# A change to a kernel

A Trainium2 kernel in raw Bass. Each change is traced through the code before it is run; then its result is given, and at the end why.

## The inputs

From the reference program:

~~~python
D_MODEL = 1024
BATCH = 1
SEQ = 1024
DEPTH = 1
N_META = 16
WINDOW = 128
BLOCK = 128
PREFIX = BLOCK
PAD_FRONT = PREFIX - N_META
ATT_HEADS = 8
ATT_KV_HEADS = 2
ATT_HEAD_DIM = 64
ATT_GROUP = ATT_HEADS // ATT_KV_HEADS
ATT_Q = ATT_HEADS * ATT_HEAD_DIM
ATT_KV = ATT_KV_HEADS * ATT_HEAD_DIM
DN_HEADS = 4
DN_HEAD_DIM = 128
DN_W = DN_HEADS * DN_HEAD_DIM
DN_CHUNK = 64
CONV_WIDTH = 4
D_FF = -(-8 * D_MODEL // (3 * 256)) * 256
RMS_EPS = 1e-6
IN_SIZES = (ATT_Q, ATT_KV, ATT_KV, DN_W, DN_W, DN_W, DN_W, DN_HEADS, DN_HEADS, D_MODEL, D_MODEL)
IN_WIDTH = ATT_Q + 2 * ATT_KV + 4 * DN_W + 2 * DN_HEADS + 2 * D_MODEL
kernel_name = "hybrid_swa_sink_gated_deltanet_parallel"
_drawn_inputs = setup_inputs
def setup_inputs(seed: int = 0) -> dict:
    key = jax.random.key(seed)
    ks = jax.random.split(key, 20)
    f32 = jnp.float32
    nrm = lambda k, shape, scale: jax.random.normal(k, shape, f32) * scale
    gain = lambda k, shape: 1.0 + 0.02 * jax.random.normal(k, shape, f32)
    dt = jnp.exp(jax.random.uniform(ks[5], (DEPTH, DN_HEADS), f32, jnp.log(1e-3), jnp.log(1e-1)))
    return {
        "x": nrm(ks[0], (BATCH, SEQ, D_MODEL), 1.0),
        "meta_tokens": nrm(ks[1], (N_META, D_MODEL), 1.0),
        "w_in": nrm(ks[2], (DEPTH, D_MODEL, IN_WIDTH), D_MODEL ** -0.5),
        "b_in": nrm(ks[3], (DEPTH, IN_WIDTH), 0.02),
        "conv_w": nrm(ks[4], (DEPTH, CONV_WIDTH, 3 * DN_W), CONV_WIDTH ** -0.5),
        "a_log": jnp.log(jax.random.uniform(ks[6], (DEPTH, DN_HEADS), f32, 1.0, 16.0)),
        "dt_bias": dt + jnp.log(-jnp.expm1(-dt)),
        "dn_norm_w": gain(ks[7], (DEPTH, DN_HEAD_DIM)),
        "att_sinks": nrm(ks[8], (DEPTH, ATT_HEADS), 1.0),
        "w_att_out": nrm(ks[9], (DEPTH, ATT_Q, D_MODEL), ATT_Q ** -0.5),
        "w_dn_out": nrm(ks[10], (DEPTH, DN_W, D_MODEL), DN_W ** -0.5),
        "w_out": nrm(ks[11], (DEPTH, D_MODEL, D_MODEL), D_MODEL ** -0.5),
        "norm_mix_pre": gain(ks[12], (DEPTH, D_MODEL)),
        "norm_mix_post": gain(ks[13], (DEPTH, D_MODEL)),
        "norm_ffn_pre": gain(ks[14], (DEPTH, D_MODEL)),
        "norm_ffn_post": gain(ks[15], (DEPTH, D_MODEL)),
        "w_ffn_in": nrm(ks[16], (DEPTH, D_MODEL, 2 * D_FF), D_MODEL ** -0.5),
        "w_ffn_out": nrm(ks[17], (DEPTH, D_FF, D_MODEL), D_FF ** -0.5),
    }
def setup_inputs(seed=0):
    import zlib
    import numpy as np
    out = dict(_drawn_inputs(seed))
    spreads = {}
    factors = {'dn_norm_w': 3.496,
     'att_sinks': 8.0,
     'norm_mix_post': 3.344,
     'norm_ffn_pre': 3.471,
     'norm_ffn_post': 4.973}
    for name, (base, spread) in spreads.items():
        noise = np.random.default_rng([zlib.crc32(name.encode()), seed]).standard_normal(out[name].shape)
        drawn = base * np.exp(spread * noise) if base else spread * noise
        out[name] = __import__('jax').numpy.asarray(drawn.astype(out[name].dtype))
    for name, factor in factors.items():
        out[name] = (out[name] * factor).astype(out[name].dtype)
    return out
~~~

## The kernel

This version passes the check below. Parts that the changes do not touch are left out, as marked.

~~~python
import concourse.bass as bass
from concourse import mybir
import numpy as np
F32 = mybir.dt.float32
F32R = mybir.dt.float32r
ACT = mybir.ActivationFunctionType
ALU = mybir.AluOpType
AX = mybir.AxisListType
P = 128
D = 1024
KT = D // P
TOK = 1024
NT = TOK // P
META = 16
LW = META + TOK
HALF = 512
THIRD = 352
LAST = LW - 2 * THIRD
FF = 2816
EPS = 1e-6
NEG = -1.0e30
DH = 4
HD = 64
# ... lines 24 to 29 stand in the diff
DELTA_OPS = [("KS", 0), ("P1", 1), ("DnT", 2), ("D2", 0), ("D2T", 1), ("VN", 2), ("D4", 0), ("D4T", 1), ("M2", 2),
             ("dS", 0), ("D8", 1), ("P2", 2), ("M3", 0), ("M4", 1), ("B", 2), ("BT", 0), ("gam", 1),
             ("B2", 2), ("B2T", 0), ("Ninv", 1), ("W2", 2), ("oT", 0), ("KK", 1), ("B4", 2), ("KQ", 0),
             ("W3", 2), ("vT", 0), ("TT", 2), ("kT", 0)]
SCAN = ["KS", "VN", "P1", "dS", "P2", "oT"]
FRONT = ["gam", "KK", "KQ", "vT", "kT"]
META_OPS = ["gam", "KK", "vT", "kT", "DnT", "D2", "D2T", "D4", "D4T", "M2", "D8", "M3", "M4", "VN", "dS"]
ATT_OPS = ["S00", "S01", "O0", "S10", "S11", "O1"]
def lane_of(op):
    return dict(DELTA_OPS)[op]
def ops_in(step, lane):
    every = [o for o, l in DELTA_OPS if l == lane]
    front = [o for o in every if o in FRONT]
    scan = [o for o in every if o in SCAN]
# ... lines 44 to 50 stand in the diff
    lane = lane_of(op)
    if isinstance(c, int):
        order = [o for step in range(NT + 2) for o in ops_in(step, lane)]
        return order.index((op, c)) + 1
    step = c + (op in SCAN) - (op in FRONT)
    every = [o for o, l in DELTA_OPS if l == lane]
    done = len(ops_in(0, lane)) + len(ops_in(1, lane))
    return (step - 2) * len(every) + (done + every.index(op) + 1)
def att_filled(op, c):
    return (c - 1) * len(ATT_OPS) + (ATT_OPS.index(op) + 2)
def build(nc, x, meta, w_in, b_in, conv_w, a_log, dt_bias, dn_norm_w, att_sinks, w_att, w_dn, w_out,
          n_pre, n_post, f_pre, f_post, w_fi, w_fo, out):
    qkv_d = nc.dram_tensor("qkv_scratch", [12, P, LW], F32, kind="Internal").ap()
    gate_d = nc.dram_tensor("gate_scratch", [16, P, TOK], F32, kind="Internal").ap()
    x2_d = nc.dram_tensor("x2_scratch", [8, P, TOK], F32, kind="Internal").ap()
# ... lines 66 to 76 left out
        def take(name, shape, dt=F32):
            n = 4 * int(np.prod(shape[1:]))
            t = at(name, shape, dt, cur[0])
            cur[0] += (n + 31) // 32 * 32
            assert cur[0] <= start + size, (name, cur[0] - start, size)
            return t
# ... lines 83 to 94 left out
    params = keep("params", [P, P])
# ... lines 96 to 108 left out
    small = keep("small", [P, 96])
# ... lines 110 to 117 left out
    take = region(R0, R1 - R0)
    h_hi = take("h_hi", [P, KT, LW], F32R)
    h_lo = take("h_lo", [P, KT, LW], F32R)
    take = region(R1, R2 - R1)
# ... lines 122 to 133 left out
    take = region(R2, R3 - R2)
# ... lines 135 to 138 left out
    take = region(R3, end - R3)
    xsq = take("x_square", [P, 2, D])
    take = region(R2 - 4 * NT * D, 4 * NT * D)
    xin = take("x_in", [P, NT, D])
    take = region(R2, R3 - R2)
    rawc = take("conv_in", [P, 2, 3 + LW])
    cv = take("conv_sum", [P, 2, LW])
    cs = take("stored", [P, 2, LW])
    take = region(R3, end - R3)
    sqc = take("qk_squares", [P, 2, LW])
# ... lines 149 to 155 stand in the diff
                 B4="X5", D4T="X6", M1="X7", M3="X7", W1="X7", W3="X7", M2="X8", M4="X8", W2="X8")
# ... lines 157 to 163 stand in the diff
    take = region(R0, R1 - R0)
    y_hi = take("y_hi", [P, KT, TOK], F32R)
    y_lo = take("y_lo", [P, KT, TOK], F32R)
    take = region(R1, R2 - R1)
    m_hi = take("m_hi", [P, KT, TOK], F32R)
    m_lo = take("m_lo", [P, KT, TOK], F32R)
    take = region(R2, R3 - R2)
    gin = take("gates_in", [P, 2, 2, TOK])
    mt = take("merge_parts", [P, 2, TOK])
    take = region(R2, R3 - R2)
    oT = take("o_T", [P, KT, TOK])
    take = region(R3, end - R3)
    sqt = take("square", [P, 2, TOK])
    rb = take("rms_bc", [P, TOK])
    acc = at("square_sum", [P, TOK], F32, R0 + 4 * KT * TOK)
    take = region(R0, R1 - R0)
    xtok = take("x_tokens", [P, NT, D])
    take = region(R1, R2 - R1)
    f_hi = take("f_hi", [P, KT, TOK], F32R)
    f_lo = take("f_lo", [P, KT, TOK], F32R)
    take = region(R0, R1 - R0)
    u_hi = take("u_hi", [P, KT, TOK], F32R)
    u_lo = take("u_lo", [P, KT, TOK], F32R)
    take = region(R2, R3 - R2)
    facc = take("ffn_sum", [P, KT, TOK])
    take = region(R3, end - R3)
    sg = take("silu_gate", [P, TOK])
    up = take("hidden", [P, TOK])
    take = region(R1, R2 - R1)
    x2b = take("x2_back", [P, KT, TOK])
# ... lines 194 to 196 left out
    def sem(name):
        return nc.alloc_semaphore(name)
    raw_in = [sem("raw_in0"), sem("raw_in1")]
    w_hi, w_lo = sem("w_hi"), sem("w_lo")
    mm_done = sem("mm_done")
    evac = [sem("evac0"), sem("evac1")]
    x_in = [sem("x_in0"), sem("x_in1")]
    x_sum, x_rs, x_nrm, x_tr, x_wt, x_hi, x_lo = (sem("x_sum"), sem("x_rs"), sem("x_nrm"), sem("x_tr"), sem("x_wt"),
                                                  sem("x_hi"), sem("x_lo"))
    par_in, par_tr, par_ok, wd_in, wd_h, wd_l = (sem("par_in"), sem("par_tr"), sem("par_ok"), sem("wd_in"),
                                                 sem("wd_h"), sem("wd_l"))
    consts, bc_in = sem("consts"), sem("bc_in")
    conv_in, conv_ok, silu_ok = sem("conv_in"), sem("conv_ok"), sem("silu_ok")
    dz_ok, gz_ok = sem("dz_ok"), sem("gz_ok")
    stored = [sem("stored0"), sem("stored1")]
    dab_cp, dab_tr = sem("dab_cp"), sem("dab_tr")
    dab_mm, dab_add, dab_act, dab_g, cum_mm, cols_ok = (sem("dab_mm"), sem("dab_add"), sem("dab_act"), sem("dab_g"),
                                                        sem("cum_mm"), sem("cols_ok"))
    full = [sem("lane0_full"), sem("lane1_full"), sem("lane2_full")]
    free = [sem("lane0_read"), sem("lane1_read"), sem("lane2_read")]
    s_full, s_free, p_full, p_free = sem("score_full"), sem("score_read"), sem("probT_full"), sem("probT_read")
    qkv_in = [sem("qkv_in0"), sem("qkv_in1")]
    qk_sq, qk_sum, norm_ok, col_ok = sem("qk_sq"), sem("qk_sum"), sem("norm_ok"), sem("col_ok")
    sq_ok, rr_ok, a1_ok, a2_ok, dt_ok, dl_ok, dlb_ok, de_ok, m1_ok, w1_ok, dn_ok = (
        sem("sq_ok"), sem("rr_ok"), sem("a1_ok"), sem("a2_ok"), sem("dt_ok"), sem("dl_ok"), sem("dlb_ok"),
        sem("de_ok"), sem("m1_ok"), sem("w1_ok"), sem("dn_ok"))
    o_ok, osq_ok, ored_ok, of_ok, on_ok = sem("o_ok"), sem("osq_ok"), sem("ored_ok"), sem("of_ok"), sem("on_ok")
    win_ok, sc_ok, nm_ok, ex_ok, rec_ok, pr_ok = (sem("win_ok"), sem("sc_ok"), sem("nm_ok"), sem("ex_ok"),
                                                  sem("rec_ok"), sem("pr_ok"))
    pcopy = sem("pcopy")
    y_h, y_l, gate_in = sem("y_h"), sem("y_l"), [sem("gate_in0"), sem("gate_in1")]
    mrg, m_h, m_l = sem("mrg"), sem("m_h"), sem("m_l")
    o_sq, o_sum, xt_in = sem("o_sq"), sem("o_sum"), sem("xt_in")
    n_mm, n_add, n_pow, n_dg, n_bc, n_rb = (sem("n_mm"), sem("n_add"), sem("n_pow"), sem("n_dg"), sem("n_bc"),
                                            sem("n_rb"))
    xt_ps, x2_ok, x2_st, fw, f_h, f_l = (sem("xt_ps"), sem("x2_ok"), sem("x2_st"), sem("fw"), sem("f_h"),
                                         sem("f_l"))
# ... lines 234 to 241 stand in the diff
        if isinstance(value, int) and value <= 0:
            return
        eng.wait_ge(s, value)
    def settle(eng):
        eng.wait_ge(consts, 1)
    def steps(eng, first, last, body, peel=0):
        for n in range(first, first + peel):
            body(n, n // 2, n % 2)
        s = first + peel
        if s == last:
            return
        assert (last - s) % 2 == 0
        if last - s == 2:
            for n in (s, s + 1):
                body(n, n // 2, n % 2)
            return
        with eng.Fori(0, (last - s) // 2) as i:
            for u in (0, 1):
                body(i * 2 + (s + u), i + (s + u) // 2, (s + u) % 2)
# ... lines 261 to 267 left out
    def banks(b, n=2):
        return ps[:, b:b + n, :].rearrange("p a b -> p (a b)")
    def split_hi(n1, m1, u1):
        wait(nc.scalar, raw_in[u1], (m1 + 1) * 48)
        wait(nc.scalar, mm_done, n1 - 1)
        nc.scalar.activation(whi[:, u1], raw[:, u1], ACT.Copy).then_inc(w_hi, 1)
    def split_lo(n1, m1, u1):
        wait(nc.vector, w_hi, n1 + 1)
        nc.vector.tensor_tensor(wlo[:, u1], raw[:, u1], whi[:, u1].bitcast(F32), ALU.subtract).then_inc(w_lo, 1)
    def after(n, m, u):
        return (n + 1, m + u, 1 - u)
    def dense(n, m, u, hi, lo, c0, nk=KT, meta_cols=False, ks=None, bank=0, arrive=None):
        if ks is None:
            wait(nc.tensor, w_lo, n + 1)
            wait(nc.tensor, evac[u], m)
            ks = list(range(nk))
        groups = [(4 * u + bank + b, c0 + b * HALF, HALF) for b in range(2)]
        if meta_cols:
            groups = [(4 * u + b, b * THIRD, (THIRD, THIRD, LAST)[b]) for b in range(3)]
        def chunk(k, b, c, w):
            for i, (a, mv) in enumerate(((whi, hi), (whi, lo), (wlo, hi))):
                last = MM(ps[:, b, 0:w], a[:, u, k, :], mv[:, k, c:c + w],
                          start=(k == ks[0] and i == 0), stop=(k == ks[-1] and i == 2))
            return last
        if arrive:
            for k in ks:
                arrive(k)
                for b, c, w in groups:
                    last = chunk(k, b, c, w)
        else:
            for b, c, w in groups:
                for k in ks:
                    last = chunk(k, b, c, w)
        return last
# ... lines 302 to 304 left out
    def _(sp):
# ... lines 306 to 310 left out
        for dst, cnt, src in ((GRP, 18, b_in[K0:DAB0]), (R_BG, 16, b_in[G0:G0 + 2048]), (R_PRE, 8, n_pre),
                              (R_POST, 8, n_post), (R_FPRE, 8, f_pre), (R_FPOST, 8, f_post), (R_DNW, 1, dn_norm_w),
                              (R_CONV, 48, conv_w.rearrange("k c -> (k c)"))):
            sp.dma_start(prow[dst:dst + cnt, :], src.rearrange("(t p) -> t p", p=P)).then_inc(par_in, 16)
        def load(n, m, u, pieces):
            wait(sp, w_lo, n - 1)
            for dst, src in pieces:
                sp.dma_start(dst, src).then_inc(raw_in[u], 48 // len(pieces))
# ... lines 319 to 322 left out
        def q_w2(n, m, u):
            j = n - N_Q
            wait(sp, w_lo, n - 1)
# ... lines 326 to 333 left out
        def merge_w(n, m, u):
            wait(sp, w_lo, n - 1)
            c = (n - N_MERGE) * P
            for g in range(2):
                src = w_att[g * GRP * HD:(g + 1) * GRP * HD, bass.ds(c, P)].rearrange("(j p) c -> p j c", p=HD)
                sp.dma_start(raw[g * HD:(g + 1) * HD, u, 0:4, :], src).then_inc(raw_in[u], 16)
# ... lines 340 to 350 left out
        for dst, src in ((dab_b, b_in[DAB0:DAB0 + 8]), (dtb, dt_bias), (alog, a_log), (sink, att_sinks)):
            sp.dma_start(dst[:], src.rearrange("(a c) -> a c", a=1).to_broadcast([P, src.shape[0]])).then_inc(bc_in, 16)
# ... lines 353 to 380 left out
        steps(sp, N_G + 2, N_MERGE, g_step)
        g_step(N_MERGE, N_MERGE // 2, 0)
        g_step(N_MERGE + 1, N_MERGE // 2, 1)
        sp.wait_ge(mm_done, N_MERGE)
# ... lines 385 to 387 left out
        def chunk_load(c, m, u):
            if isinstance(c, int) and c == 2:
                sp.wait_ge(full[lane_of("dS")], filled("dS", 0))
            elif not (isinstance(c, int) and c == 1):
                wait(sp, full[lane_of("P1")], filled("P1", c - 2))
            sp.dma_start(qkv[:, u], qkv_d[:, :, bass.ds((c - 1) * P + META, P)].rearrange("t p c -> p t c")
                         ).then_inc(qkv_in[u], 16)
# ... lines 395 to 402 stand in the diff
            for g in range(2):
                sp.dma_start(gin[:, u, g, :], gate_d[bass.ds(j + 8 * g, 1)].rearrange("a p c -> p (a c)")
                             ).then_inc(gate_in[u], 16)
        gates_load(N_MERGE, N_MERGE // 2, 0)
        gates_load(N_MERGE + 1, N_MERGE // 2, 1)
# ... lines 408 to 410 left out
        steps(sp, N_MERGE + 2, N_OUT, merge_step)
        out_w(N_OUT, N_OUT // 2, 0)
        out_w(N_OUT + 1, N_OUT // 2, 1)
        sp.wait_ge(mm_done, N_OUT)
        sp.dma_start(xtok[:], x.rearrange("(t p) d -> p t d", p=P)).then_inc(xt_in, 16)
        steps(sp, N_OUT + 2, N_FF, out_w)
# ... lines 417 to 425 left out
        n0 = N_FF
        for gi, sz in enumerate(FF_GROUPS):
            in_w, out_w2 = ffn_weights(n0, sum(FF_GROUPS[:gi]), sz)
            if gi == 0:
# ... lines 430 to 432 left out
                sp.dma_start(x2_d.rearrange("t p c -> p t c"), oT[:]).then_inc(x2_st, 16)
# ... lines 434 to 439 left out
        sp.wait_ge(mm_done, n0 - KT)
        sp.dma_start(x2b[:], x2_d.rearrange("t p c -> p t c")).then_inc(x2_back, 16)
# ... lines 442 to 447 left out
    def _(pool):
# ... lines 449 to 542 left out
        def lower(c, L=P):
            pool.wait_ge(dn_ok, c + 1)
            g.tensor_tensor(buf["En"][0:L, :, 0:L], buf["t1"][0:L, :, 0:L], buf["Dn"][0:L, :, 0:L],
                            ALU.subtract).then_inc(de_ok, 1)
        def plus_one(dst, src, c, signal, L=P):
            pool.wait_ge(free[lane_of(src)], filled(src, c))
            g.tensor_tensor(buf[dst][0:L, :, 0:L], buf[src][0:L, :, 0:L],
                            ident[0:L, 0:L].unsqueeze(1).to_broadcast([L, DH, L]), ALU.add).then_inc(signal, 1)
        def out_norm(c, u):
# ... lines 552 to 560 left out
            g.tensor_tensor(buf["on"][:], buf["op"][:], OF.unsqueeze(2).to_broadcast([P, DH, P]),
                            ALU.mult).then_inc(on_ok, 1)
        def windows(c, u, first=False):
            if not first:
                pool.wait_ge(s_full, att_filled("O1", c - 2))
# ... lines 566 to 568 left out
        def probs(c, i):
            pool.wait_ge(rec_ok, (c - 1) * 4 + (i + 1))
            pb = prob[:, i % 2]
            g.tensor_tensor(pb, pb, small[:, 56 + 2 * (i % 2):58 + 2 * (i % 2)].unsqueeze(2)
                            .to_broadcast([P, 2, META + 2 * P]), ALU.mult).then_inc(pr_ok, 1)
# ... lines 574 to 596 left out
        pool.wait_ge(s_free, 1)
# ... lines 598 to 602 left out
        def merge_add(n, m, u):
            pool.wait_ge(evac[u], m + 1)
            wait(pool, m_l, n - N_MERGE)
            g.tensor_tensor(mt[:, 0, :], mt[:, 0, :], mt[:, 1, :], ALU.add).then_inc(mrg, 1)
        steps(pool, N_MERGE, N_OUT, merge_add, peel=2)
        def sum_squares(base, acc):
            pool.wait_ge(o_sq, base + 2)
            g.tensor_tensor(acc[:], sqt[:, 0, :], sqt[:, 1, :], ALU.add).then_inc(o_sum, 2)
            for k in range(2, KT - 1):
                g.drain()
                pool.wait_ge(o_sq, base + k + 1)
                g.tensor_tensor(acc[:], acc[:], sqt[:, k % 2, :], ALU.add).then_inc(o_sum, 1)
        sum_squares(0, acc)
        sum_squares(KT, acc)
        n0 = N_FF
        done = 0
        for sz in FF_GROUPS:
            def hidden_lo(j, m, u, done=done, n0=n0):
                pool.wait_ge(u_h, j + (done + 1))
                g.tensor_tensor(u_lo[:, bass.ds(j, 1), :].rearrange("p a c -> p (a c)"), up[:],
                                u_hi[:, bass.ds(j, 1), :].rearrange("p a c -> p (a c)").bitcast(F32),
                                ALU.subtract).then_inc(u_l, 1)
            steps(pool, 0, sz, hidden_lo)
# ... lines 626 to 631 stand in the diff
        def x_square(t, m, u):
            act.wait_ge(x_in[u], (m + 1) * 16)
            if not (isinstance(t, int) and t < 2):
                act.wait_ge(x_rs, t - 1)
            if isinstance(t, int) and t == 0:
                src, w = xmeta[:], META
            else:
                src, w = xin[:, bass.ds(t - 1, 1), :].rearrange("p a c -> p (a c)"), P
            settle(act)
            a.activation(xsq[0:w, u, :], src, ACT.Square, accum_out=small[0:w, u:u + 1]).then_inc(x_sum, 1)
        def x_high(t, u, c, w=P):
            act.wait_ge(x_wt, t + 1)
            settle(act)
            a.activation(h_hi[:, :, bass.ds(c, w)], xw[:, u, 0:KT * w].rearrange("p (k c) -> p k c", k=KT),
                         ACT.Copy).then_inc(x_hi, 1)
# ... lines 647 to 659 left out
        a.activation(wd_hi[:], wd_raw[:], ACT.Copy).then_inc(wd_h, 1)
        def bias(base, j):
            return params[:, bass.ds(j + base, 1)]
        def kv_out(n, m, u):
            split_hi(*after(n, m, u))
            act.wait_ge(mm_done, n + 1)
            dst = (ak, av)[n]
# ... lines 667 to 669 left out
            a.activation(dst[:, c + 2 * THIRD:], ps[:, 4 * u + 2, 0:LAST], ACT.Identity,
                         bias=params[:, GRP + n:GRP + n + 1]).then_inc(evac[u], 1)
        kv_out(0, 0, 0)
        kv_out(1, 0, 1)
        def q_out(n, m, u):
            split_hi(*after(n, m, u))
            act.wait_ge(mm_done, n + 1)
            settle(act)
            a.activation(aq[:, bass.ds(n - N_Q, 1), :].rearrange("p a c -> p (a c)"), banks(4 * u), ACT.Identity,
                         bias=bias(0, n - N_Q)).then_inc(evac[u], 1)
# ... lines 680 to 692 left out
        def dn_out(n, m, u):
# ... lines 694 to 698 left out
            act.wait_ge(mm_done, n + 1)
# ... lines 700 to 703 left out
            a.activation(rawc[:, u, 3 + 2 * THIRD:], ps[:, 4 * u + 2, 0:LAST], ACT.Identity,
                         bias=b).then_inc(evac[u], 1)
# ... lines 706 to 722 left out
        def gate_out(n, m, u):
# ... lines 724 to 728 left out
            a.drain().then_inc(evac[u], 1)
# ... lines 730 to 739 left out
        a.activation(dabe[:, :, 0:4], dabe[:, :, 0:4], ACT.Ln, bias=1.0).then_inc(dab_act, 1)
# ... lines 741 to 748 left out
        def copy_of(op, c, L=P, dst=None):
            lane = lane_of(op)
            act.wait_ge(full[lane], filled(op, c))
            a.activation(buf[dst or op][0:L, :, 0:L], delta_bank(op)[0:L, :, 0:L], ACT.Copy).then_inc(free[lane], 1)
        def decays(c, L):
            act.wait_ge(a2_ok, c + 1)
            a.activation(buf["DL"][0:L, :, 0:L], buf["DL"][0:L, :, 0:L], ACT.Exp).then_inc(dl_ok, 1)
            act.wait_ge(a1_ok, c + 1)
            a.activation(buf["DT"][0:L, :, 0:L], buf["DT"][0:L, :, 0:L], ACT.Exp).then_inc(dt_ok, 1)
        def exps(c, i):
            act.wait_ge(nm_ok, (c - 1) * 4 + (i + 1))
            s = i % 2
            for h in range(2):
                a.activation(prob[:, s, h, :], prob[:, s, h, :], ACT.Exp, scale=HD ** -0.5,
                             bias=tiny[:, 56 + 4 * s + h:57 + 4 * s + h], accum_out=tiny[:, 64 + 4 * s + h:65 + 4 * s + h])
            a.activation(tiny[:, 66 + 4 * s:68 + 4 * s], tiny[:, 58 + 4 * s:60 + 4 * s], ACT.Exp).then_inc(ex_ok, 1)
        def probs_T(c, kv):
            act.wait_ge(p_full, (c - 1) * 2 + (kv + 2))
            a.activation(pt[0:META, 0, :], ps[0:META, APB, :], ACT.Copy)
            a.activation(pt[:, 1:3, :], ps[:, APB + 1:APB + 3, :], ACT.Copy).then_inc(p_free, 1)
        def att_out(c, kv):
            act.wait_ge(s_full, att_filled(f"O{kv}", c))
            settle(act)
            a.activation(ya[kv * HD:(kv + 1) * HD, :, bass.ds((c - 1) * P, P)],
                         ps[kv * HD:(kv + 1) * HD, AS, :].rearrange("p (j c) -> p j c", j=GRP),
                         ACT.Copy).then_inc(s_free, 1)
# ... lines 775 to 777 left out
        act.wait_ge(full[lane_of("VN")], filled("VN", 0))
        a.activation(buf["vn"][0:META], delta_bank("VN")[0:META], ACT.Copy).then_inc(free[lane_of("VN")], 1)
        decays(1, P)
        def out_squares(c):
            act.wait_ge(free[lane_of("P2")], filled("P2", c))
# ... lines 783 to 786 left out
        def mixer(c, m, u, scan, front):
# ... lines 788 to 794 left out
            if scan:
# ... lines 796 to 803 left out
            copy_of("Ninv", c)
            att_out(c, 0)
            copy_of("B4", c)
            exps(c, 2)
            exps(c, 3)
# ... lines 809 to 823 stand in the diff
            settle(act)
            a.activation(m_hi[:, bass.ds(n - N_MERGE, 1), :].rearrange("p a c -> p (a c)"), mt[:, 0, :],
                         ACT.Copy).then_inc(m_h, 1)
        steps(act, N_MERGE, N_OUT, merge_hi, peel=0)
        def square(src, idx, u, signal=True):
# ... lines 829 to 837 stand in the diff
            if isinstance(n, int) and n == N_OUT:
                act.wait_ge(m_l, KT)
            square(banks(4 * u), n - N_OUT, u)
            a.activation(oT[:, bass.ds(n - N_OUT, 1), :].rearrange("p a c -> p (a c)"), banks(4 * u),
                         ACT.Copy).then_inc(evac[u], 1)
        steps(act, N_OUT, N_FF, out_evac, peel=2)
        root(1)
        split_hi(*after(N_FF, N_FF // 2, 0))
        for k in range(KT):
            act.wait_ge(x2_ok, k + 1)
            a.activation(f_hi[:, k, :], oT[:, k, :], ACT.Copy, scale=params[:, R_FPRE + k:R_FPRE + k + 1]
# ... lines 849 to 858 stand in the diff
                    a.activation(sg[:], sg[:], ACT.Silu).then_inc(sg_ok, 1)
                else:
                    j = m - n0 // 2
                    act.wait_ge(up_ok, j + (done + 1))
# ... lines 863 to 869 stand in the diff
            def split_square(n, m, u, n1=n1):
                if not (isinstance(n, int) and n == n1 + KT - 1):
                    split_hi(*after(n, m, u))
                if not (isinstance(n, int) and n == n1):
                    k = n - n1 - 1
                    act.wait_ge(fa_ok, k + 1)
                    square(facc[:, bass.ds(k, 1), :].rearrange("p a c -> p (a c)"), k + 2 * KT, 1 - u)
            if gi < 2:
                steps(act, n1, n1 + KT, only_split)
            else:
                steps(act, n1, n1 + KT - 2, split_square, peel=2)
                for n in (n1 + KT - 2, n1 + KT - 1):
# ... lines 882 to 888 stand in the diff
            if t >= NT // 2 and t % 2:
                continue
            act.wait_ge(ot_ps, t + 1)
            if t >= 4:
                act.wait_ge(out_st[t % 4], t // 4 * 16)
            a.activation(otile[:, t % 4, :], banks(2 * (t % 4)), ACT.Copy).then_inc(ot_ok[t % 4], 1)
    @block.vector
    def _(dve):
        v = nc.vector
        dve.wait_ge(par_tr, 1)
        v.tensor_copy(params[:, 0:NROWS], ps[:, 3, 0:NROWS]).then_inc(par_ok, 1)
        v.drain()
        def x_norm(t, u):
            dve.wait_ge(x_rs, t + 1)
            if isinstance(t, int) and t == 0:
                src, w = xmeta[:], META
            else:
                src, w = xin[:, bass.ds(t - 1, 1), :].rearrange("p a c -> p (a c)"), P
            v.tensor_scalar(xn[0:w, u, :], src, small[0:w, 6 + u:7 + u], None, ALU.mult).then_inc(x_nrm, 1)
        def x_weight(t, u, w=P):
# ... lines 909 to 911 left out
            v.tensor_tensor(xw[:, u, 0:KT * w].rearrange("p (k c) -> p k c", k=KT),
                            banks(4 + 2 * u)[:, 0:KT * w].rearrange("p (k c) -> p k c", k=KT),
                            params[:, R_PRE:R_PRE + KT].unsqueeze(2).to_broadcast([P, KT, w]),
                            ALU.mult).then_inc(x_wt, 1)
# ... lines 916 to 932 left out
        v.tensor_tensor(wd_lo[:], wd_raw[:], wd_hi[:].bitcast(F32), ALU.subtract).then_inc(wd_l, 1)
# ... lines 934 to 936 left out
        def conv(n, m, u):
            split_lo(*after(n, m, u))
            j = n - N_DN
            dve.wait_ge(evac[u], m + 1)
# ... lines 941 to 949 left out
        steps(dve, N_DN, N_DZ, conv, peel=2)
# ... lines 951 to 955 left out
        v.tensor_tensor(dabx[:], ps[:, 3, 0:8 * (NT + 1)].rearrange("p (t c) -> p t c", c=8),
                        dab_b[:].unsqueeze(1).to_broadcast([P, NT + 1, 8]), ALU.add).then_inc(dab_add, 1)
        dve.wait_ge(qk_sum, 2 * DH)
        v.tensor_scalar(rr[:].rearrange("p t c -> p (t c)"), ps[:, 7, 0:8 * (NT + 1)], EPS, None,
                        ALU.add).then_inc(norm_ok, 1)
# ... lines 961 to 1038 left out
        evac_of("dS", 0, lambda b: v.tensor_copy(buf["S"][:], b))
# ... lines 1040 to 1048 left out
        def z_rows(c, u):
# ... lines 1050 to 1053 left out
                last = v.scalar_tensor_tensor(buf["Z"][:, h, :], delta_bank("KS")[:, h, :], scols[:, u, 8 + h:9 + h],
                                              buf[f"vb{u}"][:, h, :], ALU.mult, ALU.add)
            last.then_inc(free[lane], 1)
# ... lines 1057 to 1059 left out
        def state(c, u):
            lane = lane_of("dS")
            dve.wait_ge(full[lane], filled("dS", c))
            for h in range(DH):
                last = v.scalar_tensor_tensor(buf["S"][:, h, :], buf["S"][:, h, :], scols[:, u, 4 + h:5 + h],
                                              delta_bank("dS")[:, h, :], ALU.mult, ALU.add)
            last.then_inc(free[lane], 1)
            v.drain()
        def out_sum(c):
            evac_of("P2", c, lambda b: v.tensor_tensor(buf["op"][:], b, buf["o1"][:], ALU.add))
        def gated(c):
            evac_of("oT", c, lambda b: v.tensor_tensor(yd[:, :, bass.ds((c - 1) * P, P)], b,
                                                       gz[:, :, bass.ds((c - 1) * P, P)], ALU.mult))
        def scores(c, i):
            s = i % 2
            dve.wait_ge(s_full, att_filled(["S00", "S01", "S10", "S11"][i], c))
# ... lines 1076 to 1078 left out
            v.tensor_tensor(pb, ps[:, AS:AS + 2, 0:META + 2 * P],
                            mask[:].unsqueeze(1).to_broadcast([P, 2, META + 2 * P]), ALU.add).then_inc(s_free, 1)
# ... lines 1081 to 1088 left out
            v.tensor_tensor(tiny[:, 58 + 4 * s:60 + 4 * s], sink[:, kh:kh + 2], t0, ALU.subtract).then_inc(nm_ok, 1)
        def denominators(c, i):
# ... lines 1091 to 1095 left out
            v.reciprocal(small[:, 56 + 2 * s:58 + 2 * s], tiny[:, 76 + 2 * s:78 + 2 * s]).then_inc(rec_ok, 1)
        def mixer(c, m, u, scan, front):
# ... lines 1098 to 1118 left out
            if scan:
                gated(c - 1)
# ... lines 1121 to 1127 left out
                diagonal(c + 1)
            scores(c, 3)
            if front:
                values(c + 1, w)
            denominators(c, 2)
# ... lines 1133 to 1150 stand in the diff
            dve.wait_ge(mm_done, n + 1)
            dve.wait_ge(gate_in[u], (m - N_MERGE // 2 + 1) * 32)
            v.tensor_tensor(mt[:, 0, :], banks(4 * u), gin[:, u, 0, :], ALU.mult)
            v.tensor_tensor(mt[:, 1, :], banks(4 * u + 2), gin[:, u, 1, :], ALU.mult).then_inc(evac[u], 1)
            dve.wait_ge(m_h, n - N_MERGE + 1)
            v.tensor_tensor(m_lo[:, bass.ds(n - N_MERGE, 1), :].rearrange("p a c -> p (a c)"), mt[:, 0, :],
                            m_hi[:, bass.ds(n - N_MERGE, 1), :].rearrange("p a c -> p (a c)").bitcast(F32),
                            ALU.subtract).then_inc(m_l, 1)
        steps(dve, N_MERGE, N_OUT, merge_mul)
        steps(dve, N_OUT, N_FF, lambda n, m, u: split_lo(*after(n, m, u)))
        def rms(r):
            dve.wait_ge(n_add, r)
            v.reciprocal(rb[:], rb[:]).then_inc(n_rb, 1)
            v.drain()
        rms(1)
        def f_low(k):
            dve.wait_ge(f_h, k + 1)
            v.scalar_tensor_tensor(f_lo[:, k, :], oT[:, k, :], params[:, R_FPRE + k:R_FPRE + k + 1],
                                   f_hi[:, k, :].bitcast(F32), ALU.mult, ALU.subtract).then_inc(f_l, 1)
        def weighted(k):
            v.scalar_tensor_tensor(oT[:, k, :], oT[:, k, :], params[:, R_POST + k:R_POST + k + 1], rb[:],
                                   ALU.mult, ALU.mult)
        split_lo(*after(N_FF, N_FF // 2, 0))
        weighted(0)
        for k in range(KT):
            v.drain()
            dve.wait_ge(xt_ps, k + 1)
            v.tensor_tensor(oT[:, k, :], oT[:, k, :], banks(2), ALU.add).then_inc(x2_ok, 1)
            if k + 1 < KT:
# ... lines 1180 to 1190 stand in the diff
                dve.wait_ge(mm_done, n + 1)
                if u == 0:
                    v.tensor_tensor(sg[:], banks(0), rb[:], ALU.mult).then_inc(gr_ok, 1)
                    v.drain().then_inc(evac[0], 1)
                else:
                    wait(dve, u_l, j + done)
                    v.tensor_tensor(up[:], banks(4), rb[:], ALU.mult).then_inc(evac[1], 1)
# ... lines 1198 to 1204 stand in the diff
                    split_lo(*after(n, m, u))
                dve.wait_ge(mm_done, n + 1)
                dst = facc[:, bass.ds(n - n1, 1), :].rearrange("p a c -> p (a c)")
                if gi == 0:
                    if isinstance(n, int) and n == n1:
                        dve.wait_ge(x2_st, 16)
                    last = v.tensor_copy(dst, banks(4 * u))
                else:
                    last = v.tensor_tensor(dst, dst, banks(4 * u), ALU.add)
                last.then_inc(evac[u], 1)
                if gi == 2:
                    v.drain().then_inc(fa_ok, 1)
            if gi == 0:
                steps(dve, n1, n1 + KT, down, peel=2)
            elif gi == 1:
                v.drain()
                steps(dve, n1, n1 + KT, down)
            else:
                v.drain()
                steps(dve, n1, n1 + KT - 2, down)
                down(n1 + KT - 2, (n1 + KT - 2) // 2, 0)
# ... lines 1226 to 1240 stand in the diff
            dve.wait_ge(ot_ps, t + 1)
            dve.wait_ge(out_st[t % 4], 16)
            v.tensor_copy(otile[:, t % 4, :], banks(2 * (t % 4))).then_inc(ot_ok[t % 4], 1)
    @block.tensor
    def _(pe):
# ... lines 1246 to 1248 left out
        def x_tile(t, m, u, w=P):
            pe.wait_ge(x_nrm, t + 1)
            if not (isinstance(t, int) and t < 2):
                pe.wait_ge(x_wt, t - 1)
            for k in range(KT):
                last = TR(banks(4 + 2 * u)[:, k * w:(k + 1) * w], xn[0:w, u, k * P:(k + 1) * P], ident[0:w, 0:w])
# ... lines 1255 to 1258 left out
        for n in range(2):
            dense(n, 0, n, h_hi, h_lo, META, meta_cols=True).then_inc(mm_done, 1)
        steps(pe, N_Q, N_DN, lambda n, m, u: dense(n, m, u, h_hi, h_lo, META).then_inc(mm_done, 1))
        def conv_in_mm(n, m, u):
            dense(n, m, u, h_hi, h_lo, META, meta_cols=True).then_inc(mm_done, 1)
# ... lines 1264 to 1275 left out
        pe.wait_ge(evac[0], N_DZ // 2)
# ... lines 1277 to 1283 left out
        plain = lambda n, m, u: dense(n, m, u, h_hi, h_lo, META).then_inc(mm_done, 1)
# ... lines 1285 to 1299 left out
        for u in range(2):
            pe.wait_ge(evac[u], N_MERGE // 2)
# ... lines 1302 to 1305 left out
        def fill(op, c, L, make, *waits):
            lane = lane_of(op)
            pe.wait_ge(free[lane], filled(op, c) - 1) if not (isinstance(c, int) and filled(op, c) == 1) else None
# ... lines 1309 to 1313 left out
            last.then_inc(full[lane], 1)
        def ready(op, c):
            return free[lane_of(op)], filled(op, c)
        def own(op, c, u, L=P, *waits):
            q = lambda t: qkv[:, u, t, 0:L]
            X = lambda k, h: buf[k][0:L, h, 0:L]
            bank = lambda h: delta_bank(op)[0:L, h, 0:L]
# ... lines 1321 to 1338 left out
        def scan_of(op, c, u, *waits):
            q = lambda t: qkv[:, u, t, :]
            X = lambda k, h: buf[k][:, h, :]
            pair = dict(KS=lambda h: (q(4 + h), X("S", h)), VN=lambda h: (X(f"TT{u}", h), X("Z", h)),
                        dS=lambda h: (X(f"kd{u}", h), X("vn", h)), P1=lambda h: (q(h), X("S", h)),
                        P2=lambda h: (X(f"attT{u}", h), X("vn", h)))
            if op == "oT":
                fill(op, c, P, lambda h: TR(delta_bank(op)[:, h, :], X("on", h), ident[:]), *waits)
            else:
                fill(op, c, P, lambda h: MM(delta_bank(op)[:, h, :], *pair[op](h), start=True, stop=True), *waits)
# ... lines 1349 to 1370 left out
        def att_out(c, kv, u):
            op = f"O{kv}"
            pe.wait_ge(s_free, att_filled(op, c) - 1)
# ... lines 1374 to 1399 left out
        def mixer(c, m, u, scan, front):
# ... lines 1401 to 1437 left out
            own("B4", c, u, P, ready("B2T", c))
            if front:
                own("KQ", c + 1, w)
            own("W3", c, u, P, ready("B4", c), ready("W2", c))
# ... lines 1442 to 1444 left out
            own("TT", c, u, P, ready("Ninv", c), ready("W3", c))
            prob_T(c, 2)
            if front:
                own("kT", c + 1, w)
            prob_T(c, 3)
            att_out(c, 1, u)
        def last_scan(c, u):
# ... lines 1452 to 1468 stand in the diff
                for b in range(2):
                    last = MM(ps[:, 6 + b, :], ones[:], src[:, b * HALF:(b + 1) * HALF],
                              start=(s is o_sum), stop=(s is o_sq))
            last.then_inc(n_bc, 1)
            pe.drain().then_inc(o_sum, 1)
        def out_tile(n, m, u):
            first = isinstance(n, int) and n == N_OUT
            arrive = (lambda k: pe.wait_ge(m_l, k + 1)) if first else None
            dense(n, m, u, m_hi, m_lo, 0, arrive=arrive).then_inc(mm_done, 1)
        steps(pe, N_OUT, N_FF, out_tile, peel=2)
        rms(1)
        def residual(k):
            if k:
                pe.wait_ge(x2_ok, k)
            for t in range(NT):
                last = TR(banks(2)[:, t * P:(t + 1) * P], xtok[:, t, k * P:(k + 1) * P], ident[:])
# ... lines 1485 to 1487 left out
        for u in range(2):
            pe.wait_ge(evac[u], N_FF // 2)
        for u in range(2):
            pe.wait_ge(w_lo, N_FF + 1 + u)
        pe.wait_ge(n_rb, 1)
# ... lines 1493 to 1498 stand in the diff
                    for i, (a, mv) in enumerate(((whi, f_hi), (whi, f_lo), (wlo, f_hi))):
                        last = MM(ps[:, 4 * u + b, :], a[:, u, k, :], mv[:, k, b * HALF:(b + 1) * HALF],
# ... lines 1501 to 1507 stand in the diff
                  lambda n, m, u: dense(n, m, u, f_hi, f_lo, 0).then_inc(mm_done, 1))
            n1 = n0 + 2 * sz
            def down(n, m, u, n1=n1, gi=gi, sz=sz, done=done):
                arrive = (lambda k: pe.wait_ge(u_l, done + k + 1)) if isinstance(n, int) and n == n1 else None
                dense(n, m, u, u_hi, u_lo, 0, nk=sz, arrive=arrive).then_inc(mm_done, 1)
            steps(pe, n1, n1 + KT, down, peel=2)
# ... lines 1514 to 1523 stand in the diff
                last = TR(banks(2 * (t % 4))[:, k * P:(k + 1) * P], facc[:, k, t * P:(t + 1) * P], ident[:])
            last.then_inc(ot_ps, 1)
    block.__exit__(None, None, None)
_INS = ["x", "meta_tokens", "w_in", "b_in", "conv_w", "a_log", "dt_bias", "dn_norm_w", "att_sinks", "w_att_out",
# ... lines 1528 to 1545 left out
~~~

## The check

Each version is built for the chip and then run in the instruction-level simulator with its race detector on. The run must end, and the outputs must be finite and agree with the reference within bounds. A version can fail by a data race, a semaphore race, a deadlock, NaN or inf, wrong values, a read of memory that it has not written, or a refusal by the build. The simulator fills memory that was never written with NaN and refuses most reads of bytes that still belong to an earlier tile.

## Change 1, to the kernel above

~~~diff
--- before.py
+++ after.py
@@ -24,6 +24,7 @@
 GRP = 4
 Q0, K0, V0, DN0, DZ0, DAB0, G0 = 0, 512, 640, 768, 2304, 2816, 2824
 N_KV, N_Q, N_DN, N_DZ, N_G, N_MERGE, N_OUT, N_FF = 0, 2, 6, 18, 22, 38, 46, 54
+POOL_ADDS = 3
 FF_GROUPS = [8, 8, 6]
 R_BIAS, R_BG, R_PRE, R_POST, R_FPRE, R_FPOST, R_DNW, R_CONV = 0, 22, 38, 46, 54, 62, 70, 71
 NROWS = R_CONV + 48
@@ -44,7 +45,7 @@
     if step == 0:
         return [(o, 0) for o in META_OPS if lane_of(o) == lane] + [(o, 1) for o in front]
     if step == NT + 1:
-        return [(o, NT) for o in scan]
+        return [(o, NT) for o in scan if o != "dS"]
     part = [o for o in every if (step > 1 or o not in scan) and (step < NT or o not in front)]
     return [(o, step + (o in front) - (o in scan)) for o in part]
 def filled(op, c):
@@ -149,7 +150,7 @@
     take = region(R0, R1 - R0)
     qkv = take("qkv", [P, 2, 12, P])
     names = ["X1", "X2", "X3", "X4", "X5", "X6", "X7", "X8", "En", "Ninv", "TT0", "t1", "DT", "DL", "attT0",
-             "vb0", "kd0", "Z", "vn", "o1", "op", "osq", "on", "S"]
+             "vb0", "kd0", "Z", "vn", "o1", "osq", "S"]
     buf = {k: take("b_" + k, [P, DH, P]) for k in names}
     vwin.append(take("v_window1", [P, 2, P]))
     where = dict(Dn="X1", B="X1", DnT="X2", BT="X2", D2="X3", D8="X3", B2="X3", D2T="X4", B2T="X4", D4="X5",
@@ -157,7 +158,7 @@
     for k, v in where.items():
         buf[k] = buf[v]
     take = region(R3, end - R3)
-    buf.update({k: take("b_" + k, [P, DH, P]) for k in ("TT1", "attT1", "vb1", "kd1")})
+    buf.update({k: take("b_" + k, [P, DH, P]) for k in ("TT1", "attT1", "vb1", "kd1", "op", "on")})
     take = region(R2, R3 - R2)
     ya = take("y_att", [P, GRP, TOK])
     yd = take("y_dn", [P, DH, TOK])
@@ -234,8 +235,12 @@
     gr_ok = sem("gr_ok")
     sg_ok, up_ok, u_h, u_l = sem("sg_ok"), sem("up_ok"), sem("u_h"), sem("u_l")
     fa_ok, x2_back, x3_ok = sem("fa_ok"), sem("x2_back"), sem("x3_ok")
+    o_sc, x3_pool = sem("o_sc"), sem("x3_pool")
     ot_ps, ot_ok = sem("ot_ps"), [sem(f"ot_ok{i}") for i in range(4)]
     out_st = [sem(f"out_st{i}") for i in range(4)]
+    yd_ok = sem("yd_ok")
+    Y_PARTS = [(ya, slice(0, TOK), slice(0, 4)), (yd, slice(0, TOK - P), slice(4, 8)),
+               (yd, slice(TOK - P, TOK), slice(4, 8))]
     TR = nc.tensor.transpose
     MM = nc.tensor.matmul
     def wait(eng, s, value):
@@ -395,8 +400,8 @@
         steps(sp, 1, NT + 1, chunk_load, peel=2)
         def gates_load(n, m, u):
             if isinstance(n, int) and n < N_MERGE + 2:
-                sp.wait_ge(y_l, 2)
-                sp.wait_ge(y_h, 2)
+                sp.wait_ge(y_l, 3)
+                sp.wait_ge(y_h, 3)
             else:
                 sp.wait_ge(mrg, n - N_MERGE - 1)
             j = n - N_MERGE
@@ -626,6 +631,13 @@
             done += sz
             n0 += 2 * sz + KT
         sum_squares(2 * KT, rb)
+        pool.wait_ge(x2_back, 16)
+        for b in range(2):
+            half_of = slice(b * HALF, (b + 1) * HALF)
+            for k in range(POOL_ADDS):
+                pool.wait_ge(o_sc, b * KT + k + 1)
+                last = g.tensor_tensor(facc[:, k, half_of], facc[:, k, half_of], x2b[:, k, half_of], ALU.add)
+            last.then_inc(x3_pool, 1)
     @block.scalar
     def _(act):
         a = nc.scalar
@@ -809,15 +821,19 @@
             copy_of("TT", c, dst=f"TT{u}")
             probs_T(c, 1)
             att_out(c, 1)
+        def y_high(i):
+            src, dst, k = Y_PARTS[i]
+            a.activation(y_hi[:, k, dst], src[:, :, dst], ACT.Copy).then_inc(y_h, 1)
         def last_scan(c, u):
             copy_of("VN", c, dst="vn")
+            act.wait_ge(s_free, att_filled("O1", NT))
+            act.wait_ge(full[lane_of("P2")], filled("P2", c))
+            y_high(0)
             out_squares(c)
+            y_high(1)
+            act.wait_ge(yd_ok, 1)
+            y_high(2)
         mixer_steps(act, mixer, last_scan)
-        act.wait_ge(full[lane_of("oT")], filled("oT", NT))
-        act.wait_ge(s_free, att_filled("O1", NT))
-        a.activation(y_hi[:, 0:4, :], ya[:], ACT.Copy).then_inc(y_h, 1)
-        act.wait_ge(free[lane_of("oT")], filled("oT", NT))
-        a.activation(y_hi[:, 4:8, :], yd[:], ACT.Copy).then_inc(y_h, 1)
         def merge_hi(n, m, u):
             split_hi(*after(n, m, u))
             act.wait_ge(mrg, n - N_MERGE + 1)
@@ -829,9 +845,9 @@
             settle(act)
             wait(act, o_sum, idx - 1)
             a.activation(sqt[:, u, :], src, ACT.Square, scale=float(D) ** -0.5).then_inc(o_sq, 1)
-        def root(r):
+        def root(r, cut=slice(0, TOK)):
             act.wait_ge(n_bc, r)
-            a.activation(rb[:], banks(6), ACT.Sqrt, bias=small[:, 5:6]).then_inc(n_add, 1)
+            a.activation(rb[:, cut], banks(6)[:, cut], ACT.Sqrt, bias=small[:, 5:6]).then_inc(n_add, 1)
         def out_evac(n, m, u):
             split_hi(*after(n, m, u))
             act.wait_ge(mm_done, n + 1)
@@ -849,10 +865,12 @@
                          ).then_inc(f_h, 1)
             square(oT[:, k, :], KT + k, k % 2)
         root(2)
+        for n in (N_FF + 2, N_FF + 3):
+            split_hi(n, n // 2, n % 2)
         n0, done = N_FF, 0
         for gi, sz in enumerate(FF_GROUPS):
             def gate(n, m, u, n0=n0, done=done):
-                if not (isinstance(n, int) and n == N_FF):
+                if not (isinstance(n, int) and n < N_FF + 3):
                     split_hi(*after(n, m, u))
                 if u == 0:
                     act.wait_ge(gr_ok, m - n0 // 2 + (done + 1))
@@ -863,7 +881,7 @@
                     settle(act)
                     a.activation(u_hi[:, bass.ds(j, 1), :].rearrange("p a c -> p (a c)"), up[:],
                                  ACT.Copy).then_inc(u_h, 1)
-            steps(act, n0, n0 + 2 * sz, gate, peel=2)
+            steps(act, n0, n0 + 2 * sz, gate, peel=4)
             n1 = n0 + 2 * sz
             def only_split(n, m, u):
                 split_hi(*after(n, m, u))
@@ -882,7 +900,8 @@
                     split_square(n, n // 2, n % 2)
                 act.wait_ge(fa_ok, KT)
                 square(facc[:, KT - 1, :], 3 * KT - 1, 1)
-                root(3)
+                for b in range(2):
+                    root(3, slice(b * HALF, (b + 1) * HALF))
             done += sz
             n0 = n1 + KT
         for t in range(NT):
@@ -1133,18 +1152,23 @@
             if front:
                 keys(c + 1, w)
             denominators(c, 3)
+        def y_low(i):
+            src, dst, k = Y_PARTS[i]
+            dve.wait_ge(y_h, i + 1)
+            v.tensor_tensor(y_lo[:, k, dst], src[:, :, dst], y_hi[:, k, dst].bitcast(F32),
+                            ALU.subtract).then_inc(y_l, 1)
         def last_scan(c, u):
             z_rows(c, u)
             state_out(c, u)
-            state(c, u)
+            v.drain()
             out_sum(c)
-            gated(c)
+            for i in range(3):
+                if i == 2:
+                    gated(c)
+                    v.drain().then_inc(yd_ok, 1)
+                y_low(i)
         dve.wait_ge(gz_ok, 1)
         mixer_steps(dve, mixer, last_scan)
-        for i, src in enumerate((ya, yd)):
-            dve.wait_ge(y_h, i + 1)
-            v.tensor_tensor(y_lo[:, 4 * i:4 * i + 4, :], src[:], y_hi[:, 4 * i:4 * i + 4, :].bitcast(F32),
-                            ALU.subtract).then_inc(y_l, 1)
         def merge_mul(n, m, u):
             split_lo(*after(n, m, u))
             v.drain()
@@ -1180,11 +1204,24 @@
                 weighted(k + 1)
             v.drain()
             f_low(k)
+        dve.wait_ge(n_bc, 2)
+        for u, dst in enumerate((sg, up)):
+            dve.wait_ge(mm_done, N_FF + 1 + u)
+            v.tensor_copy(dst[:], banks(4 * u)).then_inc(evac[u], 1)
+        for n in (N_FF + 2, N_FF + 3):
+            split_lo(n, n // 2, n % 2)
         rms(2)
+        v.tensor_tensor(sg[:], sg[:], rb[:], ALU.mult).then_inc(gr_ok, 1)
+        v.tensor_tensor(up[:], up[:], rb[:], ALU.mult)
+        v.drain()
+        dve.wait_ge(sg_ok, 1)
+        v.tensor_tensor(up[:], up[:], sg[:], ALU.mult).then_inc(up_ok, 1)
         n0, done = N_FF, 0
         for gi, sz in enumerate(FF_GROUPS):
             def prod(n, m, u, n0=n0, done=done):
-                if not (isinstance(n, int) and n == N_FF):
+                if isinstance(n, int) and n < N_FF + 2:
+                    return
+                if not (isinstance(n, int) and n == N_FF + 2):
                     split_lo(*after(n, m, u))
                 v.drain()
                 j = m - n0 // 2
@@ -1198,7 +1235,7 @@
                     v.drain()
                     dve.wait_ge(sg_ok, j + (done + 1))
                     v.tensor_tensor(up[:], up[:], sg[:], ALU.mult).then_inc(up_ok, 1)
-            steps(dve, n0, n0 + 2 * sz, prod, peel=2)
+            steps(dve, n0, n0 + 2 * sz, prod, peel=4)
             n1 = n0 + 2 * sz
             def down(n, m, u, n1=n1, gi=gi, split=True):
                 if split:
@@ -1226,15 +1263,18 @@
                 down(n1 + KT - 1, (n1 + KT - 1) // 2, 1, split=False)
             done += sz
             n0 = n1 + KT
-        rms(3)
         dve.wait_ge(x2_back, 16)
         for b in range(2):
             half_of = slice(b * HALF, (b + 1) * HALF)
+            dve.wait_ge(n_add, 3 + b)
+            v.reciprocal(rb[:, half_of], rb[:, half_of])
+            v.drain()
             for k in range(KT):
                 v.scalar_tensor_tensor(facc[:, k, half_of], facc[:, k, half_of],
-                                       params[:, R_FPOST + k:R_FPOST + k + 1], rb[:, half_of], ALU.mult, ALU.mult)
-            v.drain()
-            for k in range(KT):
+                                       params[:, R_FPOST + k:R_FPOST + k + 1], rb[:, half_of],
+                                       ALU.mult, ALU.mult).then_inc(o_sc, 1)
+            v.drain()
+            for k in range(POOL_ADDS, KT):
                 last = v.tensor_tensor(facc[:, k, half_of], facc[:, k, half_of], x2b[:, k, half_of], ALU.add)
             last.then_inc(x3_ok, 1)
         for t in range(NT // 2 + 1, NT, 2):
@@ -1452,17 +1492,21 @@
             scan_of("KS", c, u, ready("TT", c))
             scan_of("P1", c, u)
             scan_of("VN", c, u, ready("KS", c))
-            scan_of("dS", c, u, ready("VN", c))
-            scan_of("P2", c, u)
+            scan_of("P2", c, u, ready("VN", c))
+            pe.wait_ge(s_free, att_filled("O1", NT))
+            pe.wait_ge(w_lo, N_MERGE + 1)
+            pe.wait_ge(y_l, 1)
+            dense(N_MERGE, N_MERGE // 2, 0, y_hi, y_lo, 0, ks=range(0, 4), bank=0)
             scan_of("oT", c, u, (on_ok, c))
         mixer_steps(pe, mixer, last_scan)
-        pe.wait_ge(y_l, 2)
+        pe.wait_ge(y_l, 3)
         def merge(n, m, u):
             wait(pe, w_lo, n + 1)
             wait(pe, evac[u], m)
-            dense(n, m, u, y_hi, y_lo, 0, ks=range(0, 4), bank=0)
+            if not (isinstance(n, int) and n == N_MERGE):
+                dense(n, m, u, y_hi, y_lo, 0, ks=range(0, 4), bank=0)
             dense(n, m, u, y_hi, y_lo, 0, ks=range(4, 8), bank=2).then_inc(mm_done, 1)
-        steps(pe, N_MERGE, N_OUT, merge)
+        steps(pe, N_MERGE, N_OUT, merge, peel=2)
         def rms(r):
             for src, s, value in ((acc if r < 3 else rb, o_sum, r * KT - 1), (sqt[:, 1, :], o_sq, r * KT)):
                 pe.wait_ge(s, value)
@@ -1493,6 +1537,8 @@
         for k in range(KT):
             if k + 1 < KT:
                 residual(k + 1)
+            if k == KT - 1:
+                rms(2)
             pe.wait_ge(f_l, k + 1)
             for u in range(2):
                 for b in range(2):
@@ -1501,7 +1547,6 @@
                                   start=(k == 0 and i == 0), stop=(k == KT - 1 and i == 2))
                 if k == KT - 1:
                     last.then_inc(mm_done, 1)
-        rms(2)
         n0, done = N_FF, 0
         for gi, sz in enumerate(FF_GROUPS):
             steps(pe, n0 + 2 * (gi == 0), n0 + 2 * sz,
@@ -1514,10 +1559,12 @@
             done += sz
             n0 = n1 + KT
         rms(3)
-        pe.wait_ge(n_rb, 3)
         for t in range(NT):
             if t % (NT // 2) == 0:
                 pe.wait_ge(x3_ok, 1 + t // (NT // 2))
+                pe.wait_ge(x3_pool, 1 + t // (NT // 2))
+            if t == 3:
+                pe.wait_ge(n_add, 4)
             if t >= 4:
                 pe.wait_ge(ot_ok[t % 4], 1)
             for k in range(KT):
~~~

### Trace

1. The hunks in order.
 - `POOL_ADDS = 3`.
 - `ops_in` drops `dS` from step NT+1 (lane 0).
 - `op` and `on` move from region R0 to R3. `osq`, `S` and `v_window1` shift down.
 - Semaphores `o_sc`, `x3_pool`, `yd_ok` and the list `Y_PARTS` are new.
 - `gates_load` waits for 3 instead of 2 on `y_l` and `y_h`.
 - Pool adds k=0..2 of `facc` + `x2b`.
 - ACT writes `y_hi` in three parts inside `last_scan`.
 - `root` takes a cut. `split_hi` of 56 and 57 comes early, and `gate` peels 4.
 - `root(3)` runs twice.
 - DVE writes `y_lo` in three parts and no longer runs `state(8)`.
 - DVE copies banks 0-1 and 4-5 into `sg`/`up` and peels 4 of `prod`.
 - The tail's wait on `n_add` and its reciprocal of `rb` run by halves.
 - PE runs half of merge tile 38 before `oT`, and `rms(2)` one k earlier.
 - PE's final waits change.

2. Lane counts without `dS(8)`. Step 9 of lane 0 is [KS, oT], lane 1 is [P1], lane 2 is [VN, P2]. PE issues KS, P1, VN, P2, oT, which matches each lane. `filled("oT", 8)` comes from `order.index`, so it falls by one on every engine alike. `fill` for oT waits for the free count of KS, which `z_rows` raises. No printed line asks for `filled("dS", 8)`. Counts agree.

3. Layout of R0 in bytes. `qkv` is 0..12288, X1..X8 12288..28672, En 28672, Ninv 30720, TT0 32768, t1 34816, DT 36864, DL 38912, attT0 40960, vb0 43008, kd0 45056, Z 47104, vn 49152, o1 51200, osq 53248, S 55296, `v_window1` 57344..58368. `y_hi` is 0..32768 and `y_lo` 32768..65536. The last chunk has u = 8 % 2 = 0.

4. Does `y_high(0)` (0..16384) hit live bytes? It covers qkv, X1 and X2. ACT waits `full[lane_of("P2")]` for P2(8). KS and P1, the last qkv readers, precede P2 on PE, and the Trainium skill states that matmuls complete in program order. The X buffers fed the inversion whose `TT` KS waited for. `ya` is complete by `act.wait_ge(s_free, att_filled("O1", NT))`. Closed by those two waits.

5. Does `y_low(0)` (32768..49152) hit TT0, attT0, kd0 or Z? It follows `out_sum(c)`, which waits for P2(8), and VN came before it. kd0's only reader would be dS(8), which is gone. vb0 was read by DVE itself in `z_rows`, with a `v.drain()` between. Closed.

6. `y_high(1)` writes `y_hi[4:8]` columns 0..895, over X3..Ninv, all dead by then. It reads yd chunks 1..7. `gated(7)` precedes `out_sum(8)` on DVE, whose free increment `out_squares` waits for. Closed by `act.wait_ge(free[lane_of("P2")], filled("P2", c))`.

7. `y_low(1)` writes rows of 3584 bytes at 49152, 53248, 57344 and 61440. The first covers vn and part of o1; P2 has read vn, and o1 was read by DVE's `out_sum`. The second covers osq and part of S; S was last read by KS and P1. The third covers `v_window1`, last read by O1, which `y_h` orders. For osq, ACT's write precedes `y_high(1)`, and DVE waits `y_h` 2. Is there another reader of osq? `out_squares` and the first nine lines of `out_norm` are left out. If Pool reduces osq, nothing printed orders that read before this write, since `on_ok` reaches DVE only through `gated`. If the squares use `accum_out`, as `x_square` and `exps` do, osq has no reader. The printed lines leave this open; it stays a risk.

8. `op` and `on` in R3. TT1, attT1, vb1, kd1 take 8192 bytes, `op` 8192..10240, `on` 10240..12288. `sqt` plus `rb` already take 12288 there, so the region fits. `qk_squares` reaches 8320; PE read it before `qk_sum` 2*DH, which DVE waited for long before the first `out_sum`. `rb` is written by `root(1)`, after oT has read `on`. Closed.

9. Early merge on PE: `dense(N_MERGE, ..., ks=range(0, 4), bank=0)` writes banks 0 and 1. `evac` was awaited before the mixer, and `w_lo` 39 comes from the split of tile 38 done ahead. Do the lanes hold banks 0 or 1? The constants AS, APB and `delta_bank` are left out. The `s_free` wait covers a score area there, and nothing printed puts a lane there. Deadlock? `y_l` 1 needs `y_h` 1 and P2, and P2 is issued first. oT then waits for `on_ok`, which needs ACT's `out_squares`, issued after `y_high(0)`. No cycle. `merge` at int 38 (peel=2) skips the repeated half, so nothing accumulates twice.

10. `y_high(2)` waits `yd_ok`, raised by a drain after `gated(8)`; `y_low(2)` waits `y_h` 3. PE waits `y_l` 3. `gin` overwrites ya only after both counts are 3, and `mt` over yd is written by DVE after its own wait on `y_h` 3. Closed.

11. `rms(2)` before `f_l` 8. At k=7, `residual(7)` has been issued at k=6, so x2_ok 8, f_h 8 and o_sq 16 are reachable. `o_sum`: 7+1 from the first round plus 7 gives 15, the value awaited. Banks 6-7 differ from 0, 1, 4, 5 and 2-3. PE's earlier `n_rb` 1 wait covers the `root(1)` read. Closed.

12. `sg` and `up` are the bytes of `sqt[:,0]` and `sqt[:,1]`. DVE waits `n_bc` 2, raised by the last matmul reading `sqt[:,1]`, and `o_sum` 15 covers Pool's reads. `mm_done` 55 and 56 guard banks 0-1 and 4-5. `evac[0]` and `evac[1]` each gain one, and `prod` returns for 54 and 55, so 28 is what tile 56 waits for. `gr_ok`, `sg_ok` and `up_ok` each get their first increment once. Drains separate copy, `rb` reciprocal and products. Closed.

13. Splits. 56 and 57 are done early; `gate` skips n < 57 and `prod` skips through 56, so tile 58 is split at n=57. `split_hi(56)` waits `mm_done` 55, `split_hi(57)` 56: each slot's last reader. Peel 4 leaves 12, 12 and 8 steps, all even.

14. The tail. `root(3)` raises `n_add` to 3 and then 4, and DVE waits `3 + b` before each half. `o_sc` runs 1..16; Pool waits b*8+k+1 for k=0..2, and DVE adds k=3..7, so columns are disjoint. `x2b` is awaited by both. Does `last.then_inc(x3_pool, 1)` cover Pool's k=0 and 1? The Trainium skill states that each Q7 core starts the next instruction after its share of the current one, and completion joins all eight. So k=2 done implies the earlier ones done. PE waits both semaphores at t=0 and t=4. Tile t=3 writes banks 6-7, where ACT's second root reads bank 7; `pe.wait_ge(n_add, 4)` closes it. Only SBUF operands reach Pool.

15. Operands: ACT and DVE slices are legal, and the equal-size bitcast of a slice is of the kind `f_hi[:, k, :].bitcast(F32)` already uses.

16. Weighing. No certain fault was found. The riskiest access is `y_low(1)` over osq, vn and S: `out_sum`'s wait on P2 and `y_h` 2 close all but a possible Pool reader of osq, which is hidden. The next is the hidden bank map in step 9. The first would be a data race. The printed lines support a pass.

Verdict before the run: it passes the check (chance of passing: 72 in 100).

### Result

The version passed the check.

## Why change 1 passed

A near version failed with a data race:

~~~text
RaceCondition: Single-core race (core 0)
READ(b_o1_120) without proper synchronization with prior op WRITE(b_o1_120) which is DVE instruction #586, but this READ is only synchronized with DVE instructions through #585.
Prior Instruction I-3584 : DVE TensorTensor wait:S[lane1_full]>=70 out=[dt.float32@b_o1_120_set:[[512, 128], [1, 512]]] in=[dt.float32@ps_set+3072:[[4096, 128], [1, 512]], dt.float32@scan_cols_71_set:[[40, 128], [1, 4], [0, 128]]] op=AluOpType.mult  update:S[lane1_read]++1
[cut]
~~~

From that version to this one:

~~~diff
--- before.py
+++ after.py
@@ -1161,4 +1161,5 @@
             z_rows(c, u)
             state_out(c, u)
+            v.drain()
             out_sum(c)
             for i in range(3):
@@ -1563,4 +1564,6 @@
                 pe.wait_ge(x3_ok, 1 + t // (NT // 2))
                 pe.wait_ge(x3_pool, 1 + t // (NT // 2))
+            if t == 3:
+                pe.wait_ge(n_add, 4)
             if t >= 4:
                 pe.wait_ge(ot_ok[t % 4], 1)
~~~

The easiest break was in DVE's `last_scan`. The change removes `state(c, u)`, whose body ends in `v.drain()`. That drain was what separated the write of `o1` in `state_out(c, u)` from its read in `out_sum(c)`, which adds `buf["o1"][:]`. The passing version puts `v.drain()` in the same place.

The near version lacks it. Its message names a READ of `b_o1_120` that is synchronized only through DVE instruction #585. The writer is #586, a TensorTensor that reads PSUM after `lane1_full` and raises `lane1_read`, as the P1 evacuation does. The wait for P2 in `out_sum` does not help: `P2` is in lane 2, and PE's P2 needs `VN`, not the P1 evacuation.

The deciding rule is the checker's, shown by the message: queue order alone does not order a DVE write before a DVE read. The Trainium skill (VectorE: DVE Perf Modes) agrees that a same-engine read-after-write is unsafe without a wait. Whether this pair would read stale bytes on a chip is not run.

The near version also lacks `pe.wait_ge(n_add, 4)` at `t == 3`. There `banks(6)` would be written while ACT's second `root(3)` may still read bank 7. The message does not name that pair, so its failure is not run.

The trace in hindsight. The forecast was right. The trace did not reach the main risk, though. Step 7 says of `o1` only that it "was read by DVE's `out_sum`", and asks nothing about its write in `state_out` or the drain that left with `state`. Step 5 mentions the new drain only for `vb0`. Step 14 did find the second protection, `pe.wait_ge(n_add, 4)` against the bank 7 read, and it holds.

The simulator found no race at the `osq` overlap doubted in step 7 or at the early banks 0 and 1 of step 9, so both doubts close for the checker. Both rested on left-out lines, the Pool reader and the bank map.

To carry over. When a DVE call is removed from a sequence, check whether it carried the only drain between its neighbours' write and read of one buffer. When a final semaphore wait is dropped, check which PSUM bank reads it had covered.
